# A change to a kernel

A Trainium2 kernel in raw Bass. Each change is traced through the code before it is run; then its result is given, and at the end why.

## The inputs

From the reference program:

~~~python
D_MODEL = 1024
BATCH = 1
SEQ = 256
DEPTH = 2
HEAD_DIM = 64
MOBA_HEADS = 8
DSA_HEADS = 8
MOBA_BLOCK = 256
MOBA_TOPK = 3
MOBA_QCHUNK = 32
DSA_TOPK = 256
DSA_QBLOCK = 128
IDX_HEADS = 4
IDX_DIM = 64
REL_BUCKETS = 32
REL_MAX_DIST = 1024
MLA_HEADS = 16
MLA_Q_RANK = 384
MLA_KV_RANK = 256
MLA_NOPE = 64
MLA_ROPE = 32
MLA_V = 64
MLA_QK = MLA_NOPE + MLA_ROPE
MLA_QBLOCK = 128
ROPE_BASE = 10000.0
D_FF_DENSE = 2816
N_EXPERTS = 8
TOP_K = 2
D_FF_EXPERT = 3584
EPS = 1e-6
EVEN_IN_SIZES = [MOBA_HEADS * HEAD_DIM] * 3 + [DSA_HEADS * HEAD_DIM] * 3 + [IDX_HEADS * IDX_DIM, IDX_DIM, IDX_HEADS]
D_IN_EVEN = sum(EVEN_IN_SIZES)
ODD_IN_SIZES = [MLA_Q_RANK, MLA_KV_RANK, MLA_ROPE]
D_IN_ODD = sum(ODD_IN_SIZES)
kernel_name = "hybrid_moba_dsa_mla_moe"
_drawn_inputs = setup_inputs
def setup_inputs(seed: int = 0) -> dict:
    key = jax.random.key(seed)
    ks = iter(jax.random.split(key, 40))
    f32 = jnp.float32
    def w(shape, fan_in):
        return jax.random.normal(next(ks), shape, f32) * (fan_in ** -0.5)
    def gain(shape):
        return 1.0 + 0.1 * jax.random.normal(next(ks), shape, f32)
    NE = (DEPTH + 1) // 2
    NO = DEPTH // 2
    return {
        "x": jax.random.normal(next(ks), (BATCH, SEQ, D_MODEL), f32),
        "rel_bias": 0.5 * jax.random.normal(next(ks), (REL_BUCKETS, MOBA_HEADS + DSA_HEADS), f32),
        "mix_norm_e": gain((NE, D_MODEL)),
        "w_in_e": w((NE, D_MODEL, D_IN_EVEN), D_MODEL),
        "moba_q_norm": gain((NE, HEAD_DIM)),
        "moba_k_norm": gain((NE, HEAD_DIM)),
        "dsa_q_norm": gain((NE, HEAD_DIM)),
        "dsa_k_norm": gain((NE, HEAD_DIM)),
        "w_out_e": w((NE, (MOBA_HEADS + DSA_HEADS) * HEAD_DIM, D_MODEL), (MOBA_HEADS + DSA_HEADS) * HEAD_DIM),
        "ffn_norm_e": gain((NE, D_MODEL)),
        "w_gate_e": w((NE, D_MODEL, D_FF_DENSE), D_MODEL),
        "w_up_e": w((NE, D_MODEL, D_FF_DENSE), D_MODEL),
        "w_down_e": w((NE, D_FF_DENSE, D_MODEL), D_FF_DENSE),
        "mix_norm_o": gain((NO, D_MODEL)),
        "w_in_o": w((NO, D_MODEL, D_IN_ODD), D_MODEL),
        "q_a_norm": gain((NO, MLA_Q_RANK)),
        "kv_a_norm": gain((NO, MLA_KV_RANK)),
        "w_uq": w((NO, MLA_Q_RANK, MLA_HEADS * MLA_QK), MLA_Q_RANK),
        "w_ukv": w((NO, MLA_KV_RANK, MLA_HEADS * (MLA_NOPE + MLA_V)), MLA_KV_RANK),
        "mla_q_norm": gain((NO, MLA_QK)),
        "mla_k_norm": gain((NO, MLA_QK)),
        "w_out_o": w((NO, MLA_HEADS * MLA_V, D_MODEL), MLA_HEADS * MLA_V),
        "ffn_norm_o": gain((NO, D_MODEL)),
        "w_router": w((NO, D_MODEL, N_EXPERTS), D_MODEL),
        "b_router": 0.01 * jax.random.normal(next(ks), (NO, N_EXPERTS), f32),
        "w_gate_o": w((NO, N_EXPERTS, D_MODEL, D_FF_EXPERT), D_MODEL),
        "w_up_o": w((NO, N_EXPERTS, D_MODEL, D_FF_EXPERT), D_MODEL),
        "w_down_o": w((NO, N_EXPERTS, D_FF_EXPERT, D_MODEL), D_FF_EXPERT),
    }
def setup_inputs(seed=0):
    import zlib
    import numpy as np
    out = dict(_drawn_inputs(seed))
    spreads = {}
    factors = {}
    for name, (base, spread) in spreads.items():
        noise = np.random.default_rng([zlib.crc32(name.encode()), seed]).standard_normal(out[name].shape)
        drawn = base * np.exp(spread * noise) if base else spread * noise
        out[name] = __import__('jax').numpy.asarray(drawn.astype(out[name].dtype))
    for name, factor in factors.items():
        out[name] = (out[name] * factor).astype(out[name].dtype)
    return out
~~~

## The kernel

This version passes the check below. Parts that the changes do not touch are left out, as marked.

~~~python
import concourse.bass as bass
from concourse import mybir
from contextlib import ExitStack
P = 128
S = 256
TT = S // P
D = 1024
DC = D // P
HD = 64
NH = 16
IDXH = 4
BUCKETS = 32
# ... lines 13 to 15 left out
NE = 8
# ... lines 17 to 20 left out
TAKEN = -3e38
K_ID, K_IOTA, K_TRI, K_ONES = 0, 128, 256, 384
K_MASK = 512
K_COS, K_SIN = 896, 928
K_LOW = 960
K_ALL = 1024
LOG = 384
# ... lines 28 to 31 left out
NT = 512
# ... lines 33 to 55 left out
LG0 = 5
GH = NH // GROUPS
def hybrid_trunk(nc, x, rel_bias, mix_norm_e, w_in_e, moba_q_norm, moba_k_norm, dsa_q_norm,
# ... lines 59 to 70 left out
    IN_TILES = [(6 * NT, IDXW)] + [(n * NT, NT) for n in range(6)]
    IN_TURN = [0, 1, 2, None, 3, 4, None]
    C_IN = plan([rows(w_in_e, kh * 512, 4, c, n) for c, n in IN_TILES for kh in range(2)])
    C_OUTE = plan([rows(w_out_e, kh * 512, 4, n * NT, NT) for kh in range(2) for n in range(2)])
# ... lines 75 to 85 left out
    with ExitStack() as ctx:
        sems = {}
        def sem(name):
            if name not in sems:
                sems[name] = ctx.enter_context(nc.semaphore(name))
            return sems[name]
# ... lines 92 to 100 left out
        a_hi = sb("a_hi", [P, DC, S], f32r)
# ... lines 102 to 107 left out
        nm = sb("nm", [P, 2 * NH, 4])
# ... lines 109 to 114 left out
        ident = cst[:, K_ID:K_ID + P]
# ... lines 116 to 130 left out
        brev, z = place(z, "brev", [P, NH, S])
# ... lines 132 to 135 left out
        pT, _ = place(z2, "pT", [P, 2, LOG])
# ... lines 137 to 142 left out
        dmask, z1 = place(z1, "dmask", [P, LOG])
        mix_hi, z2 = place(z1, "mix_hi", [P, DC // 2, S], f32r)
# ... lines 145 to 168 left out
        EB = FFE // P - DC
# ... lines 170 to 173 left out
        sge, z = place(z, "sge", [P, 4, NT])
# ... lines 175 to 185 left out
        xT, z1 = place(z + 2 * EW, "xT", [P, DC, S])
        ffg, _ = place(z1, "ffg", [P, D])
        junk, _ = place(z2, "junk", [P, TT, NT])
        xe = nc.alloc_sbuf_tensor_at("xe", [P, DC, X_CAP], f32, offset=a_hi_at)
        back_l = nc.alloc_sbuf_tensor_at("back_l", [P, L_TILES, S], f32, offset=a_hi_at + 4 * DC * X_CAP)
        xpick = cst[:, K_MASK:K_MASK + TT * X_CAP].rearrange("p (t s) -> p t s", t=TT)
        rt_last = nm[:, :, :].rearrange("p a b -> p (a b)")
        wr = cst[:, K_COS:K_COS + DC * NE].rearrange("p (k n) -> p k n", k=DC)
        PS = ctx.enter_context(nc.psum_tensor("PS", [P, 8, NT], f32))
# ... lines 195 to 224 left out
        LAST_AT = NT + D
# ... lines 226 to 233 left out
        def e_block(f, low=False):
            if f < EB:
                return (e_lo0 if low else e_hi0)[:, f, :]
            return (a_lo if low else a_hi)[:, f - EB, P:2 * P]
        def e_four(t_tile, b, low=False):
            f = 16 * t_tile + 4 * b
            if f < EB:
                return (e_lo0 if low else e_hi0)[:, f:f + 4, :]
            return (a_lo if low else a_hi)[:, f - EB:f - EB + 4, P:2 * P]
# ... lines 243 to 254 left out
        def ups_at(u):
            return 8 * (u // 2) + 8 if u < FE_TILES - 1 else SPARE_DOWN
        def units(k, done, late):
            return [u for u in range(FE_TILES) if done(u) + late + u % 2 == k]
        M_SPARE = C_MOE + PAIRS * PAIR_CHUNKS
        F_SPARE = [16 * len(range(i, C_MOE, RAW)) for i in range(RAW)]
        H_SPARE, L_SPARE = H_MOE, L_MOE
# ... lines 262 to 267 stand in the diff
        def turn_group_bank(h):
            return (2 if h >= GH * (GROUPS - 1) else 6) + h % 2
        def turn_bank(m, half):
            return (4, 6, 4, 0, 2)[m] + half
        N_GAINS = 5
        NQ = NT // 2
        LAST_QUARTERS, ROUTE_BANK = (2, 0), 4
# ... lines 275 to 277 left out
        def _(sp):
            for c, src in enumerate(chunks):
                if c < 2:
                    cols = slice(c * NT, (c + 1) * NT)
# ... lines 282 to 292 left out
            def expert_chunk(p, k, e):
# ... lines 294 to 303 left out
                dst = place_of(n).rearrange("p (a n) -> p a n", a=1)
                if n == LAST:
                    sp.dma_start(dst[:, :, 0:LAST_AT], src[:, :, 0:LAST_AT]).then_inc(landed(n)[0], 16)
                    sp.dma_start(dst[:, :, LAST_AT:EW], src[:, :, LAST_AT:EW]).then_inc(sem("last_full"), 16)
                else:
                    sp.dma_start(dst, src).then_inc(landed(n)[0], 16)
# ... lines 310 to 314 left out
            for n in range(E_PLACES - 1):
                if n == 2:
                    sp.wait_ge(sem("at_olo"), NH)
# ... lines 318 to 328 left out
            def spare_chunk(i, k, e):
# ... lines 330 to 334 left out
                elif k < SPARE_DOWN:
                    w = (w_gate_o, w_up_o)[k // 2 % 2]
                    src = w[0][bass.ds(e, 1), (k % 2) * 512:(k % 2) * 512 + 512, FFE - NT:FFE]
# ... lines 338 to 367 left out
        def _(act):
            nsplit = [0]
            def split(c):
# ... lines 371 to 378 left out
                nc.scalar.activation(w_r[:, hi_slot(c), 0:n], raw[:, c % RAW, 0:n], ACT.Copy).then_inc(hi_done, 1)
            def split_to(c):
                while nsplit[0] < c:
                    split(nsplit[0])
            def norm_evac(q, half):
                for c in (2 * half, 2 * half + 1):
                    act.wait_ge(sem("norm_t"), 4 * q + c + 1)
                    for d in range(2):
                        dc = 2 * c + d
                        nc.scalar.activation(a_hi[:, dc, :], PS[:, 4 + c, d * S:(d + 1) * S], ACT.Copy,
                                             scale=gain[:, 8 * q + dc:8 * q + dc + 1]).then_inc(sem("norm_hi"), 1)
            def norm_squares(q, half):
# ... lines 391 to 394 left out
                cols = slice(half * NT, (half + 1) * NT)
# ... lines 396 to 398 left out
            def norm_root(q):
                act.wait_ge(sem("norm_ms"), q + 1)
                nc.scalar.activation(nst[:, q, 8:10], nst[:, q, 6:8], ACT.Sqrt).then_inc(sem("norm_rt"), 1)
            def spare_root(q):
                nc.scalar.activation(nst[:, q, 12:13], nst[:, q, 12:13], ACT.Sqrt)
            def pair_step(s):
# ... lines 405 to 418 stand in the diff
                    nc.scalar.activation(logits_of(h)[:, 0:P], logits_of(h)[:, 0:P], ACT.Exp,
                                         bias=nm[:, h, 0:1], accum_out=rs[:, h, 0:1]).then_inc(sem("at_exp"), 1)
                    nc.scalar.activation(logits_of(h)[:, P:LOG], logits_of(h)[:, P:LOG], ACT.Exp,
                                         bias=nm[:, h, 1:2], accum_out=rs[:, h, 1:2]).then_inc(sem("at_exp"), 1)
            def heads(h0, n, logits, probs_t):
                for s in range(n + 4):
                    if 3 <= s <= n + 2:
                        h = h0 + s - 3
                        act.wait_ge(sem("at_tr"), h + 1)
                        if h - h0 >= 4:
                            act.wait_ge(sem("at_pv"), h - 3)
                        nc.scalar.activation(probs_t[:, h % 4, :], PS[:, 6 + h % 2, 0:LOG], ACT.Copy)\
                            .then_inc(sem("at_pt"), 1)
                    if s < n:
                        h = h0 + s
                        act.wait_ge(sem("at_max"), h + 1)
                        nc.scalar.activation(logits[:, h % 4, 0:P], logits[:, h % 4, 0:P], ACT.Exp,
                                             bias=nm[:, h, 0:1], accum_out=rs[:, h, 0:1]).then_inc(sem("at_exp"), 1)
                        nc.scalar.activation(logits[:, h % 4, P:LOG], logits[:, h % 4, P:LOG], ACT.Exp,
                                             bias=nm[:, h, 1:2], accum_out=rs[:, h, 1:2]).then_inc(sem("at_exp"), 1)
                    if s >= 4 and (h0 + s - 4) % 2:
                        h = h0 + s - 4
                        act.wait_ge(sem("at_pv"), h + 1)
                        nc.scalar.activation(a_hi[:, h // 2 % 8, :], PS[:, h // 2 % 2, 0:S], ACT.Copy)\
# ... lines 443 to 447 left out
            act.dma_start(ident, consts[:, K_ID:K_ID + P]).then_inc(sem("id_in"), 16)
# ... lines 449 to 464 left out
            def qk_evac(m):
                for half in range(2):
# ... lines 467 to 469 left out
                    if m == 0:
                        if half == 0:
                            ins = nc.scalar.activation(iqT[:, :, :], src, ACT.Copy)
                        else:
                            ins = nc.scalar.activation(ikT[:, :], PS[:, bank, 0:S], ACT.Copy)
                    else:
                        pair, is_k = (m - 1) // 2, (m - 1) % 2
                        dst = (qT0, kT0)[is_k][:, 4 * pair + 2 * half:4 * pair + 2 * half + 2, :]
                        g = G_HEAD + m - 1 if is_k else G_ROWS + m - 1
                        ins = nc.scalar.activation(dst, src, ACT.Copy, scale=gain[:, g:g + 1])
                    ins.then_inc(sem("qk_evac"), 1)
            def squares(n):
                m = IN_TURN[n]
                act.wait_ge(mm_done, C_IN + 2 * n + 2)
# ... lines 484 to 495 left out
            split_to(C_IN + 6)
# ... lines 497 to 499 left out
            split_to(C_IN + 7)
            index_relu(0)
            index_relu(1)
            split_to(C_IN + 8)
            squares(2)
            index_relu(2)
            index_relu(3)
            root(2)
            act.wait_ge(sem("gain_set"), 1)
# ... lines 509 to 543 stand in the diff
            norm_evac(1, 0)
            norm_squares(1, 0)
            split_to(C_FF + 2)
            norm_evac(1, 1)
            norm_squares(1, 1)
            norm_root(1)
            def ff_evac(j):
                for k in range(FB0[j], FB0[j + 1]):
                    act.wait_ge(sem("ff_tr"), k + 1)
                    nc.scalar.activation(act_hi[:, 2 * k:2 * k + 2, :],
                                         PS[:, 4 + k % 4, :].rearrange("p (d t) -> p d t", d=2), ACT.Copy)\
# ... lines 555 to 579 left out
            def lat_evac(ds):
                for d in ds:
                    bank, off = ((4, 0), (4, S), (5, 0), (6, 0), (6, S))[d]
                    act.wait_ge(sem("lat_tr"), bank - 3)
                    nc.scalar.activation(latT[:, d, :], PS[:, bank, off:off + S], ACT.Copy,
# ... lines 585 to 605 left out
            def group_evac(g, half):
                for h in range(GH * g + 2 * half, GH * g + 2 * half + 2):
                    act.wait_ge(sem("grp_tr"), h + 1)
                    for s, col in enumerate((G_ROWS + 4, G_MLA + 1)):
                        nc.scalar.activation(qkT[0:QKD, h, s * S:(s + 1) * S], PS[0:QKD, turn_group_bank(h), s * S:(s + 1) * S],
                                             ACT.Copy, scale=gain[0:QKD, col:col + 1]).then_inc(sem("grp_ev"), 1)
            for g in range(GROUPS):
# ... lines 613 to 624 left out
                nc.scalar.activation(v1[:, :, g * GH * 64:(g + 1) * GH * 64].rearrange("p t (h n) -> p t h n", h=GH),
                                     kv[:, :, :, 64:128], ACT.Copy).then_inc(sem("v_read"), 1)
# ... lines 627 to 638 left out
            def turned(c, n):
                act.wait_ge(sem("norm_t"), 12 + c + 1)
                nc.scalar.activation(xT[:, 2 * c:2 * c + n, :], PS[:, 4 + c, 0:n * S].rearrange("p (d t) -> p d t", d=n),
                                     ACT.Copy).then_inc(sem("xt_act"), 1)
            def quarter_squares(q, t):
                act.wait_ge(sem("resid"), 6 + q)
                cols = slice(NT + q * NQ, NT + (q + 1) * NQ)
                dst = nst[:, 3, 2 + t:3 + t] if q else st[:, 2 + t:3 + t]
                nc.scalar.activation(junk[:, t, 0:NQ], X[:, t, cols], ACT.Square, accum_out=dst).then_inc(sem("norm_ss"), 1)
# ... lines 648 to 655 left out
            def gathered(p):
                for i in (0, 2):
                    act.wait_ge(sem("moe_gath"), 3 * p + i + 1)
                    a, b = GATHERED[i]
                    nc.scalar.activation(xe[:, a:b, :], PS[:, GATHER[i], 0:(b - a) * X_CAP].rearrange("p (d t) -> p d t", d=b - a),
                                         ACT.Copy).then_inc(sem("x_act"), 1)
# ... lines 662 to 664 left out
            def large_turned(p, j):
                act.wait_ge(sem("l_tr"), 3 * p + j + 1)
                nc.scalar.activation(e_l[:, j, :], two_banks(LARGE_UP[j]), ACT.Copy).then_inc(sem("l_ev"), 1)
# ... lines 668 to 670 left out
            def small_turned(p, j):
                act.wait_ge(sem("s_tr"), 2 * p + j + 1)
                nc.scalar.activation(e_s[:, j, :], two_banks(SMALL_UP[j]), ACT.Copy).then_inc(sem("s_ev"), 1)
            def large_result(p):
                act.wait_ge(mm_done, C_MOE + p * PAIR_CHUNKS + SMALL_DOWNS)
                for j in range(L_TILES):
                    nc.scalar.activation(y_l[:, j, :], PS[:, LARGE_DOWN[j], 0:YC], ACT.Copy).then_inc(sem("l_y"), 1)
            def small_result(p):
                act.wait_ge(mm_done, C_MOE + (p + 1) * PAIR_CHUNKS)
                nc.scalar.activation(y_s[:, 0, :], PS[:, SMALL_DOWN[0], 0:YC], ACT.Copy).then_inc(sem("s_y0"), 1)
# ... lines 681 to 695 left out
            def spare(i):
                for k in range(SPARE_CHUNKS):
                    act.wait_ge(raw_full[k % RAW], F_SPARE[k % RAW] + 16 * (k // RAW + 1) + i * (16 * SPARE_CHUNKS // RAW))
                    act.wait_ge(mm_done, M_SPARE + k - STG + 1 + i * SPARE_CHUNKS)
                    nc.scalar.activation(w_r[:, RAW + k % STG, :], raw[:, k % RAW, :], ACT.Copy).then_inc(hi_done, 1)
# ... lines 701 to 718 left out
                nc.scalar.activation(y_hi[:, :].rearrange("p (a n) -> p a n", a=2), PS[:, 0:2, :], ACT.Copy,
# ... lines 720 to 752 left out
        def _(dve):
            steps = [0]
            def step(ins):
                steps[0] += 1
                ins.then_inc(sem("dve_step"), 1)
                dve.wait_ge(sem("dve_step"), steps[0])
            nsplit = [0]
            def split(c):
# ... lines 761 to 763 left out
                if c == C_ROUTE:
                    dve.wait_ge(raw_full[c % RAW], 16 * (c // RAW + 1))
                    nc.vector.tensor_tensor(wr, raw[:, c % RAW, 0:n].rearrange("p (k n) -> p k n", k=DC),
                                            gain[:, G_FFN_O:G_FFN_O + DC].unsqueeze(2).to_broadcast([P, DC, NE]),
# ... lines 768 to 772 left out
                nc.vector.tensor_tensor(w_r[:, c % RAW, 0:n], raw[:, c % RAW, 0:n], w_r[:, hi_slot(c), 0:n],
                                        ALU.subtract).then_inc(lo_done, 1)
            def split_to(c):
                while nsplit[0] < c:
                    split(nsplit[0])
            def first_gain():
                dve.wait_ge(sem("gain0_tr"), 1)
                nc.vector.tensor_copy(gain[:, 0:DC], PS[:, 0, 0:DC]).then_inc(sem("gain0_copy"), 1)
            def gains():
                dve.wait_ge(sem("gain_tr"), 1)
                nc.vector.tensor_copy(gain[:, DC:G_ROWS], PS[:, 2, DC:G_ROWS]).then_inc(sem("gain_copy"), 1)
# ... lines 784 to 789 left out
            def norm_split(q, half):
                for c in (2 * half, 2 * half + 1):
                    dve.wait_ge(sem("norm_hi"), 8 * q + 2 * c + 2)
                    for d in range(2):
                        dc = 2 * c + d
                        nc.vector.scalar_tensor_tensor(out=a_lo[:, dc, :], in0=PS[:, 4 + c, d * S:(d + 1) * S],
                                                       scalar=gain[:, 8 * q + dc:8 * q + dc + 1],
                                                       in1=a_hi[:, dc, :].bitcast(f32), op0=ALU.mult,
                                                       op1=ALU.subtract).then_inc(sem("norm_lo"), 1)
# ... lines 799 to 805 left out
                step(nc.vector.tensor_scalar(nst[:, q, 13:15], nst[:, q, 6:8], EPS, None, ALU.mult))
                dve.wait_ge(sem("norm_rt"), q + 1)
                nc.vector.reciprocal(nst[:, q, 10:12], nst[:, q, 8:10]).then_inc(sem("norm_rc"), 1)
                dve.wait_ge(sem("norm_rc"), q + 1)
            def token_scale(q, shape):
                r = nst[:, q, 10:12]
                while len(r.shape) < len(shape):
                    r = r.unsqueeze(len(r.shape))
                return r.to_broadcast(shape)
            def pair_logits(s):
                for h in (2 * s, 2 * s + 1):
                    dve.wait_ge(sem("at_qk"), h + 1)
                    if h >= LG0:
                        dve.wait_ge(sem("at_tr"), h - LG0 + 1)
                    bank = PS[:, 4 + h % 2, :]
                    for t, (a, b) in enumerate(((0, P), (P, LOG))):
                        out, top = logits_of(h)[:, a:b], nm[:, h, 2 + t:3 + t]
                        if h >= 8:
                            ins = nc.vector.tensor_tensor(out, bank[:, a:b], brev[:, h, 0:b - a][:, ::-1], ALU.add)
                        else:
                            ins = nc.vector.tensor_tensor_reduce(out, bank[:, a:b], brev[:, h, 0:b - a][:, ::-1],
                                                                 1.0, TAKEN, ALU.add, ALU.max, top)
                    ins.then_inc(sem("at_add"), 1)
                    dve.wait_ge(sem("at_add"), h + 1)
                    if h >= 8:
                        for t, (a, b) in enumerate(((0, P), (P, LOG))):
                            out, top = logits_of(h)[:, a:b], nm[:, h, 2 + t:3 + t]
                            ins = nc.vector.tensor_tensor_reduce(out, out, dmask[:, a:b], 1.0, TAKEN, ALU.add, ALU.max, top)
                        step(ins)
                    nc.vector.tensor_scalar(nm[:, h, 0:2], nm[:, h, 2:4], -1.0, None, ALU.mult).then_inc(sem("at_max"), 1)
            def pair_norm(s):
                for h in (2 * s, 2 * s + 1):
                    dve.wait_ge(sem("at_exp"), 2 * h + 2)
                    nc.vector.reciprocal(rs[:, h, 2:4], rs[:, h, 0:2]).then_inc(sem("at_rcp"), 1)
                    dve.wait_ge(sem("at_rcp"), h + 1)
                    nc.vector.tensor_scalar(logits_of(h)[:, 0:P], logits_of(h)[:, 0:P], rs[:, h, 2:3], None, ALU.mult)\
                        .then_inc(sem("at_norm0"), 1)
# ... lines 843 to 849 stand in the diff
                        h = h0 + s
                        dve.wait_ge(sem("at_qk"), h + 1)
                        if h >= 4:
                            dve.wait_ge(sem("at_tr"), h - 3)
                        bank = PS[:, 4 + h % 2, :]
                        for t, (a, b) in enumerate(((0, P), (P, LOG))):
                            out, top = logits[:, h % 4, a:b], nm[:, h, 2 + t:3 + t]
                            if bias and h >= 8:
                                ins = nc.vector.tensor_tensor(out, bank[:, a:b], brev[:, h, 0:b - a][:, ::-1], ALU.add)
                            else:
                                ins = nc.vector.tensor_tensor_reduce(
                                    out, bank[:, a:b], brev[:, h, 0:b - a][:, ::-1] if bias else mask[:, a:b],
                                    1.0, TAKEN, ALU.add, ALU.max, top)
                        ins.then_inc(sem("at_add"), 1)
                        dve.wait_ge(sem("at_add"), h + 1)
                        if bias and h >= 8:
                            for t, (a, b) in enumerate(((0, P), (P, LOG))):
                                out, top = logits[:, h % 4, a:b], nm[:, h, 2 + t:3 + t]
                                ins = nc.vector.tensor_tensor_reduce(out, out, dmask[:, a:b], 1.0, TAKEN, ALU.add, ALU.max, top)
                            step(ins)
                        nc.vector.tensor_scalar(nm[:, h, 0:2], nm[:, h, 2:4], -1.0, None, ALU.mult).then_inc(sem("at_max"), 1)
# ... lines 871 to 877 left out
                    if s >= 5 and (h0 + s - 5) % 2:
                        h = h0 + s - 5
                        dve.wait_ge(sem("at_ohi"), h // 2 + 1)
                        nc.vector.tensor_tensor(a_lo[:, h // 2 % 8, :], PS[:, h // 2 % 2, 0:S], a_hi[:, h // 2 % 8, :],
                                                ALU.subtract).then_inc(sem("at_olo"), 1)
# ... lines 883 to 898 left out
            def top_rounds(r0, r1):
                for r in range(r0, r1):
                    nc.vector.max(top8[:, 0:8], score[:, 0:P])
                    step(nc.vector.max(top8[:, 8:16], score[:, P:LOG]))
                    nc.vector.match_replace(score[:, 0:P], top8[:, 0:8], score[:, 0:P], TAKEN)
                    step(nc.vector.match_replace(score[:, P:LOG], top8[:, 8:16], score[:, P:LOG], TAKEN))
            def pair_of(n):
                return PS[:, 2 * (n % 2):2 * (n % 2) + 2, :]
            def index_tile():
                dve.wait_ge(mm_done, C_IN + 2)
# ... lines 909 to 916 left out
            def value_tile(n):
                dve.wait_ge(mm_done, C_IN + 2 * n + 2)
                nc.vector.tensor_tensor(v0[:, :, (n // 6) * NT:(n // 6 + 1) * NT], pair_of(n), token_scale(0, [P, TT, NT]),
# ... lines 920 to 930 left out
            def normal_tile(n):
                m = IN_TURN[n]
                dve.wait_ge(sem("qk_rt"), m)
                step(nc.vector.reciprocal(st[:, 48:64], st[:, 64:80]))
                if m >= 3:
                    dve.wait_ge(sem("qk_tr"), 2 * (m - 1))
                nc.vector.tensor_tensor(qn[:, m % 2, :, :].rearrange("p t (h d) -> p t h d", d=HD),
                                        pair_of(n).rearrange("p t (h d) -> p t h d", d=HD),
                                        st[:, 48:64].rearrange("p (t h) -> p t h", t=TT).unsqueeze(3).to_broadcast([P, TT, 8, HD]),
                                        ALU.mult).then_inc(sem("tile_read"), 1)
            def index_score(h):
                dve.wait_ge(sem("idx_relu"), h + 1)
                for t, (a, b) in enumerate(((0, P), (P, LOG))):
# ... lines 944 to 949 left out
            split_to(C_IN + 4)
            index_tile()
            split_to(C_IN + 6)
            mean_squares(1)
            normal_tile(1)
            split_to(C_IN + 7)
# ... lines 956 to 958 left out
            split_to(C_IN + 8)
            mean_squares(2)
            index_score(2)
            index_score(3)
            dve.wait_ge(sem("idx_acc"), 2 * IDXH)
            normal_tile(2)
            split_to(C_IN + 9)
            top_rounds(0, 2)
            split_to(C_IN + 10)
# ... lines 968 to 1010 stand in the diff
            def residual(n, result):
                half = X[:, :, n * NT:(n + 1) * NT]
                nc.vector.tensor_tensor(half, half, result, ALU.add).then_inc(sem("resid"), 1)
            def residuals(q, c_out):
                split_to(c_out + 3)
                dve.wait_ge(mm_done, c_out + 2 + (q == 1))
# ... lines 1017 to 1025 left out
            residuals(1, C_OUTE)
            def ff_evac(j):
                for k in range(FB0[j], FB0[j + 1]):
                    dve.wait_ge(sem("ff_hi"), k + 1)
                    nc.vector.tensor_tensor(act_lo[:, 2 * k:2 * k + 2, :],
                                            PS[:, 4 + k % 4, :].rearrange("p (d t) -> p d t", d=2),
                                            act_hi[:, 2 * k:2 * k + 2, :], ALU.subtract).then_inc(sem("ff_lo"), 1)
# ... lines 1033 to 1079 left out
            for b, at in enumerate((K_COS, K_SIN)):
# ... lines 1081 to 1089 left out
            nc.vector.tensor_tensor(kpe[:, :, 0:16], rk2[0][:, :, 0:16], rk2[1][:, :, 16:32], ALU.subtract)
# ... lines 1091 to 1209 left out
            low = cst[:, K_LOW:K_LOW + NE * NE].rearrange("p (e f) -> p e f", e=NE).unsqueeze(1).to_broadcast(wide)
# ... lines 1211 to 1347 left out
            def spare(i):
                picks(i + NE, "spare_pick")
                gated_picks(pickg, i + NE, i, P, "spare_pickg")
                for k in range(SPARE_CHUNKS):
                    dve.wait_ge(hi_done, H_SPARE + k + 1 + i * SPARE_CHUNKS)
                    nc.vector.tensor_tensor(w_r[:, k % RAW, :], raw[:, k % RAW, :], w_r[:, RAW + k % STG, :],
                                            ALU.subtract).then_inc(lo_done, 1)
                    if k == 3:
                        for h in range(2):
                            dve.wait_ge(sem("spare_xhi"), 2 * i + h + 1)
                            nc.vector.tensor_tensor(a_lo[:, 4 * h:4 * h + 4, 0:P],
                                                    PS[:, 4 + h, :].rearrange("p (d t) -> p d t", d=4),
                                                    a_hi[:, 4 * h:4 * h + 4, 0:P], ALU.subtract).then_inc(sem("spare_xlo"), 1)
# ... lines 1361 to 1367 left out
                    for j in units(k, ups_at, 7):
                        dve.wait_ge(sem("spare_high"), j + 1 + i * FE_TILES)
                        nc.vector.tensor_tensor(e_four(0, j, True),
                                                PS[:, 6 + j % 2, :].rearrange("p (d t) -> p d t", d=4),
                                                e_four(0, j), ALU.subtract).then_inc(sem("spare_low"), 1)
# ... lines 1373 to 1378 left out
                nc.vector.scalar_tensor_tensor(out=y_lo[:, :].rearrange("p (a n) -> p a n", a=2),
                                               in0=PS[:, 0:2, :], scalar=st[:, 90:91],
                                               in1=y_hi[:, :].bitcast(f32).rearrange("p (a n) -> p a n", a=2),
                                               op0=ALU.mult, op1=ALU.subtract).then_inc(sem("spare_ylo"), 1)
# ... lines 1383 to 1419 left out
        def _(pool):
            def heads(h0, n, logits):
                for h in range(h0, h0 + n):
# ... lines 1423 to 1426 left out
                    row = logits_of(h) if h < NH else logits[:, h % 4, :]
                    nc.gpsimd.tensor_scalar(row[:, P:LOG], row[:, P:LOG], rs[:, h, 3:4], None,
                                            ALU.mult).then_inc(sem("at_norm"), 1)
            for m, src in enumerate((mla_q_norm, mla_k_norm)):
                pool.dma_start(grow[G_MLA + m:G_MLA + m + 1, :].rearrange("r (a n) -> r a n", a=2),
                               src[:, 0:64].unsqueeze(1).to_broadcast([1, 2, 64])).then_inc(sem("rows_in"), 16)
            for m, src in enumerate((moba_q_norm, moba_k_norm, dsa_q_norm, dsa_k_norm)):
# ... lines 1434 to 1438 left out
            with nc.allow_non_contiguous_dma(reason="a window of the table for each partition"):
                pool.dma_start(brev[:, :, :], bass.AP(bias_dram, 0, [[1, P], [LOG, NH], [1, S]]))\
# ... lines 1441 to 1448 left out
        def _(pe):
            def high(dst, xh, xl, wh, first):
                nc.tensor.matmul(dst, xh, wh, start=first, stop=False)
                nc.tensor.matmul(dst, xl, wh, start=False, stop=False)
            def low(dst, xh, wl, last):
                return nc.tensor.matmul(dst, xh, wl, start=False, stop=last)
# ... lines 1455 to 1459 left out
            def part(c, first, last, k0, kn, n, bank, xh=a_hi, xl=a_lo, norm=None, amid=None):
                def body(hi, lo, low_ready):
                    for t in range(TT):
                        for k in range(kn):
# ... lines 1464 to 1466 left out
                            high(PS[:, bank + t, 0:n], xh[:, kk, t * P:(t + 1) * P], xl[:, kk, t * P:(t + 1) * P],
# ... lines 1468 to 1470 left out
                        for k in range(kn):
                            ins = low(PS[:, bank + t, 0:n], xh[:, k0 + k, t * P:(t + 1) * P], lo[:, k, :], last and k == kn - 1)
# ... lines 1473 to 1476 left out
            def project(c0, nchunks, kn, n, bank, xh=a_hi, xl=a_lo, x0=0, norm=None):
                for q in range(nchunks):
                    part(c0 + q, q == 0, q == nchunks - 1, x0 + q * kn, kn, n, bank, xh, xl, norm)
            def norm_turn(q, half):
# ... lines 1481 to 1484 left out
                for c in (2 * half, 2 * half + 1):
                    for d in range(2):
                        for t in range(TT):
                            dc = 2 * c + d
                            ins = nc.tensor.transpose(PS[:, 4 + c, d * S + t * P:d * S + (t + 1) * P],
                                                      X[:, t, dc * P:(dc + 1) * P], ident)
                    ins.then_inc(sem("norm_t"), 1)
            def pair_mix(p):
                pe.wait_ge(sem("at_pt"), 2 * p + 2)
                if p % 4 == 0:
# ... lines 1495 to 1501 stand in the diff
                for r in range(2):
                    nc.tensor.matmul(dst[r][:, P:S], v[r][:, 1, :], pT[:, r, S:LOG], start=False, stop=True)\
                        .then_inc(sem("at_pv"), 1)
# ... lines 1505 to 1514 stand in the diff
                    pair_mix(s - 3)
                if 2 <= s < NH // 2 + 2:
                    head_turn(2 * s - 4)
                if s < NH // 2:
                    if s >= 1:
                        pe.wait_ge(sem("at_add"), 2 * s)
                    q = [qT0[HD * r:HD * r + HD, s, :] for r in range(2)]
                    k = [kT0[HD * r:HD * r + HD, s, :] for r in range(2)]
                    for r in range(2):
                        nc.tensor.matmul(PS[:, 4 + r, 0:P], q[r][:, 0:P], k[r][:, 0:P], start=True, stop=True)
                    for r in range(2):
                        nc.tensor.matmul(PS[:, 4 + r, P:LOG], q[r][:, P:S], k[r], start=True, stop=True)\
                            .then_inc(sem("at_qk"), 1)
                if 2 <= s < NH // 2 + 2:
                    head_turn(2 * s - 3)
            def heads(h0, n, q_of, k_of, v_of, probs_t):
                for s in range(n + 4):
                    if s < n:
                        h = h0 + s
                        pe.wait_ge(sem("grp_ev"), 2 * (s + 1))
                        if h >= 2:
                            pe.wait_ge(sem("at_add"), h - 1)
                        bank = PS[:, 4 + h % 2, :]
                        nc.tensor.matmul(bank[:, 0:P], q_of(h, 0), k_of(h)[:, 0:P], start=True, stop=True)
                        nc.tensor.matmul(bank[:, P:LOG], q_of(h, 1), k_of(h), start=True, stop=True).then_inc(sem("at_qk"), 1)
                    if 3 <= s <= n + 2:
                        h = h0 + s - 3
                        pe.wait_ge(sem("at_norm0"), h + 1)
                        pe.wait_ge(sem("at_norm"), h + 1)
                        if s == 3:
                            pe.wait_ge(sem("grp_ev"), 2 * GH * (GROUPS - 1))
                        if h >= 2:
                            pe.wait_ge(sem("at_pt"), h - 1)
                        lgb = (lg if h < NH else lg1)
                        for k in range(3):
                            ins = nc.tensor.transpose(PS[:, 6 + h % 2, k * P:(k + 1) * P], lgb[:, h % 4, k * P:(k + 1) * P], ident)
                        ins.then_inc(sem("at_tr"), 1)
                    if s >= 5 and s % 2:
                        h = h0 + s - 4
                        pe.wait_ge(sem("at_pt"), h + 1)
                        pe.wait_ge(sem("at_olo"), h // 2 - 1)
                        if s == 5:
                            pe.wait_ge(sem("item_read"), 2 * GROUPS - 1)
                        dst = [PS[64 * r:64 * r + 64, h // 2 % 2, 0:S] for r in range(2)]
                        for r in range(2):
                            nc.tensor.matmul(dst[r], v_of(h - 1 + r, 0), probs_t[:, (h - 1 + r) % 4, 0:S], start=True, stop=False)
                        for r in range(2):
                            nc.tensor.matmul(dst[r][:, P:S], v_of(h - 1 + r, 1), probs_t[:, (h - 1 + r) % 4, S:LOG],
# ... lines 1563 to 1572 left out
            nc.tensor.transpose(PS[:, 0, 0:DC], grow[0:DC, :], cst[0:DC, K_ID:K_ID + DC]).then_inc(sem("gain0_tr"), 1)
# ... lines 1574 to 1579 left out
            def turn_heads(m):
# ... lines 1581 to 1583 left out
                for half in range(2):
                    bank = turn_bank(m, half)
                    for d in range(2 if (m or half == 0) else 1):
                        for t in range(TT):
                            f = (2 * half + d) * P
                            src = qn[:, m % 2, t, f:f + P] if m else idxn[:, t, f:f + P]
                            ins = nc.tensor.transpose(PS[:, bank, d * S + t * P:d * S + (t + 1) * P], src, ident)
# ... lines 1591 to 1595 left out
            def tile(n, kh, amid=None):
# ... lines 1597 to 1605 left out
                part(C_IN + 2 * n + kh, kh == 0, kh == 1, 4 * kh, 4, IN_TILES[n][1], 2 * (n % 2), norm=0, amid=amid)
# ... lines 1607 to 1637 left out
            pair_step(0)
            tile(4, 1)
            pair_step(1)
            tile(5, 0)
            pair_step(2)
            tile(5, 1)
            turn_after(4)
            pair_step(3)
            tile(6, 0, lambda: turn_after(5))
            pe.wait_ge(sem("qk_evac"), 10)
            pair_step(4)
            tile(6, 1, lambda: pair_step(5))
            pair_step(6)
            def out_piece(n, dc):
                c = C_OUTE + n + 2 * (dc // 4)
                if dc % 4 == 0:
                    pe.wait_ge(hi_done, c + 1)
                    pe.wait_ge(lo_done, c + 1)
                pe.wait_ge(sem("at_olo"), dc + 1)
                hi = w_r[:, hi_slot(c), 0:4 * NT].rearrange("p (k n) -> p k n", k=4)
                lo = w_r[:, c % RAW, 0:4 * NT].rearrange("p (k n) -> p k n", k=4)
                mix = (mix_hi, mix_lo) if dc < 4 else (a_hi, a_lo)
                for t in range(TT):
                    xh, xl = mix[0][:, dc, t * P:(t + 1) * P], mix[1][:, dc, t * P:(t + 1) * P]
                    high(PS[:, 2 * n + t, :], xh, xl, hi[:, dc % 4, :], dc == 0)
                    ins = low(PS[:, 2 * n + t, :], xh, lo[:, dc % 4, :], dc == DC - 1)
                return ins
            pe.wait_ge(sem("tile_read"), 7)
            out_piece(0, 0)
            out_piece(0, 1)
            pair_step(7)
            out_piece(0, 2)
            out_piece(0, 3).then_inc(mm_done, 1)
            pair_step(8)
            out_piece(1, 0)
            out_piece(1, 1)
            pair_step(9)
            out_piece(1, 2)
            out_piece(1, 3).then_inc(mm_done, 1)
            pair_step(10)
            for dc in range(4, DC):
                ins = out_piece(0, dc)
            ins.then_inc(mm_done, 1)
            out_piece(1, 4)
            out_piece(1, 5)
            norm_turn(1, 0)
            out_piece(1, 6)
            out_piece(1, 7).then_inc(mm_done, 1)
            def turn_ff(j):
                pe.wait_ge(sem("up_read"), j + 1)
                for k in range(FB0[j], FB0[j + 1]):
                    if k >= 4:
                        pe.wait_ge(sem("ff_lo"), k - 3)
                    for d in range(2):
                        for t in range(TT):
                            f = (2 * (k - FB0[j]) + d) * P
                            ins = nc.tensor.transpose(PS[:, 4 + k % 4, d * S + t * P:d * S + (t + 1) * P],
                                                      hn[:, j % 2, t, f:f + P], ident)
# ... lines 1696 to 1707 left out
            for q in range(FFD // 256):
                pe.wait_ge(sem("ff_lo"), q + 1)
                def body(hi, lo, low_ready):
                    for half in range(2):
                        cols = slice(half * NT, (half + 1) * NT)
                        if half and q == 0:
                            pe.wait_ge(sem("up_read"), FF_TILES)
                        for t in range(TT):
                            for k in range(2):
                                f = 2 * q + k
                                high(PS[:, 2 * half + t, :], act_hi[:, f, t * P:(t + 1) * P], act_lo[:, f, t * P:(t + 1) * P],
# ... lines 1719 to 1723 left out
                        for t in range(TT):
                            for k in range(2):
                                f = 2 * q + k
                                ins = low(PS[:, 2 * half + t, :], act_hi[:, f, t * P:(t + 1) * P], lo[:, k, cols],
# ... lines 1728 to 1737 left out
            def turn_lat(ds):
                for d in ds:
                    bank, off = ((4, 0), (4, S), (5, 0), (6, 0), (6, S))[d]
                    for t in range(TT):
                        ins = nc.tensor.transpose(PS[:, bank, off + t * P:off + (t + 1) * P], latn[:, t, d * P:(d + 1) * P], ident)
# ... lines 1743 to 1760 left out
            def turn_group(g, half):
                pe.wait_ge(sem("grp_qk"), g + 1)
                for h in range(GH * g + 2 * half, GH * g + 2 * half + 2):
                    if h >= 2:
                        pe.wait_ge(sem("grp_ev"), 2 * (h - 1))
                    for s in range(2):
                        for t in range(TT):
                            ins = nc.tensor.transpose(PS[0:QKD, turn_group_bank(h), s * S + t * P:s * S + (t + 1) * P],
                                                      qk[:, g % 2, (s * TT + t) * GH + h % GH, :], ident)
# ... lines 1770 to 1790 left out
            pe.wait_ge(sem("at_olo"), NH)
# ... lines 1792 to 2167 left out
~~~

## The check

Each version is built for the chip and then run in the instruction-level simulator with its race detector on. The run must end, and the outputs must be finite and agree with the reference within bounds. A version can fail by a data race, a semaphore race, a deadlock, NaN or inf, wrong values, a read of memory that it has not written, or a refusal by the build. The simulator fills memory that was never written with NaN and refuses most reads of bytes that still belong to an earlier tile. The race detector takes semaphore waits and drains, with what follows from them, as order. Queue order serves between TensorE's matmuls and transposes, except in the row-tile case below; on another engine it does not order a compute instruction's write after an earlier compute instruction's read, whatever the distance. It also counts as data races, when nothing orders them, two engines on one PSUM bank and 32-partition quadrant, reads included; two matmuls from different row tiles of one tiling mode into one bank and quadrant; and two Pool instructions in which different Q7 cores both read or both write the same 16 partitions, the cores being counted from each operand's start partition. A wait on an engine's compute instruction covers its earlier compute instructions. Most reads of SBUF or PSUM bytes last written under another tensor's name are refused, padding included.

## Change 1, to the kernel above

~~~diff
--- before.py
+++ after.py
@@ -262,6 +262,9 @@
         SPARE_BACK = (6, 7, 4, 5)
         def logits_of(h):
             return lg[:, h % LG0, :] if h % LG0 < 4 else lg_last[:, :]
+        MIX = NT - S
+        def turned_head(h, c0, n):
+            return PS[:, 6:8, :].rearrange("p b n -> p (b n)")[:, h % 2 * LOG + c0:h % 2 * LOG + c0 + n]
         TURN_AT, EVAC_AT, LAST_TURNS, LAST_EVACS = 1, 0, (4, 6), (5, 7)
         TURN_DVE = (0, 1, 2)
         FFG_AT = 8
@@ -405,14 +408,14 @@
                 if s >= 3:
                     p = s - 3
                     act.wait_ge(sem("at_pv"), 2 * p + 2)
-                    nc.scalar.activation(mix_hi[:, p, :] if p < 4 else a_hi[:, p, :], PS[:, 7, 0:S], ACT.Copy)\
+                    nc.scalar.activation(mix_hi[:, p, :] if p < 4 else a_hi[:, p, :], PS[:, 7, MIX:MIX + S], ACT.Copy)\
                         .then_inc(sem("at_ohi"), 1)
                 if 2 <= s < NH // 2 + 2:
                     for h in (2 * s - 4, 2 * s - 3):
                         act.wait_ge(sem("at_tr"), h + 1)
                         if h >= 2:
                             act.wait_ge(sem("at_pv"), h - 1)
-                        nc.scalar.activation(pT[:, h % 2, :], PS[:, 6, 0:LOG], ACT.Copy).then_inc(sem("at_pt"), 1)
+                        nc.scalar.activation(pT[:, h % 2, :], turned_head(h, 0, LOG), ACT.Copy).then_inc(sem("at_pt"), 1)
             def pair_exp(s):
                 for h in (2 * s, 2 * s + 1):
                     act.wait_ge(sem("at_max"), h + 1)
@@ -509,35 +512,35 @@
             qk_evac(1)
             split_to(C_IN + 10)
             qk_evac(2)
-            split_to(C_IN + 11)
+            split_to(C_IN + 12)
             pair_exp(0)
-            split_to(C_IN + 12)
+            split_to(C_IN + 13)
             squares(4)
             pair_exp(1)
             root(4)
-            split_to(C_IN + 13)
+            split_to(C_IN + 14)
             pair_step(2)
             pair_exp(2)
-            split_to(C_IN + 14)
+            split_to(C_OUTE + 1)
             squares(5)
             qk_evac(3)
             pair_step(3)
             root(5)
             pair_exp(3)
-            split_to(C_OUTE + 1)
+            split_to(C_OUTE + 2)
             qk_evac(4)
             pair_step(4)
+            split_to(C_OUTE + 3)
             pair_exp(4)
-            for s in (5, 6):
-                pair_step(s)
-                pair_exp(s)
-            split_to(C_OUTE + 2)
+            pair_step(5)
+            split_to(C_OUTE + 4)
+            pair_exp(5)
+            pair_step(6)
+            pair_exp(6)
             pair_step(7)
+            pair_step(8)
             pair_exp(7)
-            pair_step(8)
-            split_to(C_OUTE + 3)
             pair_step(9)
-            split_to(C_OUTE + 4)
             pair_step(10)
             spare_root(1)
             split_to(C_FF + 1)
@@ -843,7 +846,7 @@
             def pair_low(p):
                 dve.wait_ge(sem("at_ohi"), p + 1)
                 high, low = (mix_hi, mix_lo) if p < 4 else (a_hi, a_lo)
-                nc.vector.tensor_tensor(low[:, p, :], PS[:, 7, 0:S], high[:, p, :], ALU.subtract).then_inc(sem("at_olo"), 1)
+                nc.vector.tensor_tensor(low[:, p, :], PS[:, 7, MIX:MIX + S], high[:, p, :], ALU.subtract).then_inc(sem("at_olo"), 1)
             def heads(h0, n, logits, bias):
                 for s in range(n + 5):
                     if s < n:
@@ -968,43 +971,45 @@
             top_rounds(2, 4)
             value_tile(3)
             split_to(C_IN + 11)
-            top_rounds(4, 5)
             dve.wait_ge(sem("bias_in"), 16)
             pair_logits(0)
+            top_rounds(4, 5)
             split_to(C_IN + 12)
-            top_rounds(5, 6)
+            pair_norm(0)
             pair_logits(1)
             mean_squares(4)
-            pair_norm(0)
-            normal_tile(4)
+            top_rounds(5, 6)
+            pair_norm(1)
             split_to(C_IN + 13)
             pair_logits(2)
-            pair_norm(1)
+            normal_tile(4)
             top_rounds(6, 7)
             split_to(C_IN + 14)
+            pair_norm(2)
             mean_squares(5)
+            pair_logits(3)
             pair_low(0)
-            pair_norm(2)
-            pair_logits(3)
             normal_tile(5)
+            pair_norm(3)
             split_to(C_OUTE + 1)
             top_rounds(7, 8)
             step(nc.vector.tensor_scalar(dmask[:, :], score[:, :], TAKEN / 2, MASKED, ALU.is_gt, ALU.mult))
-            for s in (4, 5):
-                pair_low(s - 3)
-                pair_norm(s - 1)
-                pair_logits(s)
+            pair_low(1)
+            pair_logits(4)
+            split_to(C_OUTE + 2)
+            pair_low(2)
+            pair_norm(4)
+            pair_logits(5)
             value_tile(6)
             pair_low(3)
             pair_norm(5)
             pair_logits(6)
-            split_to(C_OUTE + 2)
+            split_to(C_OUTE + 3)
+            pair_norm(6)
             pair_low(4)
-            pair_norm(6)
             pair_logits(7)
             pair_low(5)
             pair_norm(7)
-            split_to(C_OUTE + 3)
             pair_low(6)
             split_to(C_OUTE + 4)
             pair_low(7)
@@ -1495,7 +1500,7 @@
                     pe.wait_ge(sem("tile_read"), 4 if p == 0 else 7)
                 if p >= 1:
                     pe.wait_ge(sem("at_olo"), p)
-                dst = [PS[64 * r:64 * r + 64, 7, 0:S] for r in range(2)]
+                dst = [PS[64 * r:64 * r + 64, 7, MIX:MIX + S] for r in range(2)]
                 v = [v0[:, :, (2 * p + r) * HD:(2 * p + r + 1) * HD] for r in range(2)]
                 for r in range(2):
                     nc.tensor.matmul(dst[r], v[r][:, 0, :], pT[:, r, 0:S], start=True, stop=False)
@@ -1505,10 +1510,10 @@
             def head_turn(h):
                 pe.wait_ge(sem("at_norm0"), h + 1)
                 pe.wait_ge(sem("at_norm"), h + 1)
-                if h >= 1:
-                    pe.wait_ge(sem("at_pt"), h)
+                if h >= 2:
+                    pe.wait_ge(sem("at_pt"), h - 1)
                 for k in range(3):
-                    ins = nc.tensor.transpose(PS[:, 6, k * P:(k + 1) * P], logits_of(h)[:, k * P:(k + 1) * P], ident)
+                    ins = nc.tensor.transpose(turned_head(h, k * P, P), logits_of(h)[:, k * P:(k + 1) * P], ident)
                 ins.then_inc(sem("at_tr"), 1)
             def pair_step(s):
                 if s >= 3:
~~~

### Trace

1. The diff, in order.
 - Helpers: `MIX = NT - S` = 256. `turned_head(h, c0, n)` flattens PSUM banks 6 and 7 into 1024 columns and starts at `h % 2 * 384 + c0`.
 - ACT `pair_step`: the mix copy reads bank 7 columns 256..511 instead of 0..255; the turned-head copy reads `turned_head(h, 0, LOG)` instead of bank 6 columns 0..383.
 - ACT main sequence: `split_to`, `pair_exp` and `pair_step` calls are moved among each other.
 - DVE `pair_low`: reads bank 7 from column 256.
 - DVE main sequence: `pair_norm`, `pair_logits`, `normal_tile`, `top_rounds`, `pair_low` and `split_to` calls are moved.
 - PE `pair_mix`: `dst` moves to bank 7 columns 256..511.
 - PE `head_turn`: transposes go to `turned_head(h, k * P, P)`; the wait `at_pt >= h` becomes `at_pt >= h - 1`, only for h >= 2.

2. Layout of the new areas. Even h: columns 0..383, all in bank 6. Odd h: columns 384..767, that is bank 6 columns 384..511 and bank 7 columns 0..255. The mix holds bank 7 columns 256..511. No two areas share a byte.
 The three odd pieces are 384..511, 512..639 and 640..767, so no transpose crosses a bank edge. The ACT copy of an odd head does cross one, as a read. The Trainium skill's advanced-details page says that one instruction can read several PSUM banks on trn2. The operands are legal.

3. Accumulation bits. Does `start=True` in `pair_mix`, now beside odd-head data in bank 7, spoil anything? It clears bits over the bank, not data. The transposes are complete single writes, and TensorE issues both r groups of the mix without a transpose among them. Values are not disturbed by the bits.

4. Byte reuse with two slots. `head_turn(h)` overwrites the area of head h-2, whose copy is number h-1 on `at_pt`. `pe.wait_ge(sem("at_pt"), h - 1)` covers exactly that: h=2 waits for 1, h=3 for 2, h=15 for 14. At byte level the relaxed wait is sufficient.

5. By bank, is it still sufficient? The PSUM page states that engines must be kept apart by bank and quadrant rather than by address, and the checker counts such pairs as races. Heads 0 and 1 both use bank 6 over all 128 partitions.
 PE `pair_step(2)`: `head_turn(0)` transposes to bank 6 columns 0..383 and raises `at_tr` to 1. Next come `pe.wait_ge(sem("at_add"), 4)` and the matmuls into banks 4 and 5. Then `head_turn(1)`: waits `at_norm0 >= 2`, `at_norm >= 2`, and no `at_pt` wait because `if h >= 2:` is false. Its first transpose writes bank 6 columns 384..511.
 ACT `pair_step(2)`: `act.wait_ge(sem("at_tr"), 1)`, then the copy for h=0 reads bank 6 columns 0..383 and raises `at_pt` to 1.
 The ACT read and the PE write of head 1 are therefore in one bank and the same quadrants.

6. Does some other chain order them? `at_add >= 4` comes from DVE `pair_logits(1)`, whose heads 2 and 3 are below LG0 = 5 and so wait on no `at_tr`. `at_norm0 >= 2` comes from DVE `pair_norm(0)`, which waits `at_exp >= 4`, raised by ACT `pair_exp(0)`. On ACT that call stands before `pair_step(2)`, so it says nothing about the copy. `at_norm` comes from Pool; its printed instruction scales `row` by the reciprocal, and its preceding lines 1423-1426 are left out, but it scales SBUF rows and nothing printed links it to `at_pt`. No printed line carries `at_pt` 1 to PE before `head_turn(1)`. The removed wait, `at_pt >= h`, was that order for h=1. The access stays unordered.

7. Middle trip, s=4. `head_turn(4)` waits `at_pt >= 3`; the copy of head 3, number 4, reads bank 6 columns 384..511 and bank 7. Yet before it `pair_mix(1)` waits `at_pt >= 2 * 1 + 2` = 4, so here the even head is ordered after the copy. `head_turn(5)` waits `at_pt >= 4` and not 5, so it can write bank 6 while ACT copies head 4 from bank 6. The fault recurs in each pair, to s=9 with heads 14 and 15.

8. Bank 7, now shared. In `pair_step(3)` PE runs `pair_mix(0)`, raising `at_pv` to 2, then `head_turn(2)`, the logits and `head_turn(3)`. Head 3 writes bank 7 columns 0..255 after `at_norm0 >= 4`, `at_norm >= 4`, `at_pt >= 2`. ACT meanwhile waits `at_pv >= 2` and reads bank 7 columns 256..511 for `at_ohi`, and DVE `pair_low(0)` reads the same columns after `at_ohi >= 1`. `pe.wait_ge(sem("at_olo"), p)` stands only in `pair_mix`, so neither reader is ordered before head 3's transposes. On ACT the copy of an odd head also reads bank 7 while DVE `pair_low` may read it: for s=3, `at_ohi` is followed by copies of heads 2 and 3, with no wait on `at_olo`. More unordered bank pairs.

9. Might the reordering stop the machine earlier? PE `pair_step(2)` needs `pair_norm(0)` and `pair_logits(1)`; DVE runs both ahead of `mean_squares(4)`. `pair_norm(0)` needs ACT `pair_exp(0)`, which needs `pair_logits(0)`, placed earlier. `pair_norm(1)` needs `pair_exp(1)`, itself after `pair_logits(1)` and `squares(4)`. `pair_logits(3)` now precedes `pair_low(0)`: PE `pair_step(3)` needs `at_add >= 6` from `pair_logits(2)`, `at_norm0 >= 4` from `pair_norm(1)`, `at_pt >= 2` from ACT `pair_step(2)`, and `at_olo` is not awaited for p=0. No cycle there. `normal_tile(5)` needs `root(5)`, after ACT `pair_step(3)`, which needs `at_tr >= 4` and `at_pv >= 2`, both available.

10. Later: DVE `pair_low(2)` needs ACT `pair_step(5)`, after `pair_exp(4)`, which needs `pair_logits(4)`, placed ahead of it. PE `pair_step(5)` needs `at_olo >= 2` from `pair_low(1)` and `at_norm0 >= 8` from `pair_norm(3)`, both ahead. Printed waits give no cycle. The waits inside the `split` bodies are left out, so the moved splits cannot be fully closed.

11. Weighing. No byte is overwritten too soon, and no printed cycle appears. The bank sharing is met first at `head_turn(1)` against the ACT copy of head 0 in bank 6, then in bank 7 among PE, ACT and DVE. It needs only missing order. A data race, as a PSUM bank conflict, is forecast.

Verdict before the run: it fails with a data race (chance of passing: 4 in 100).

### Result

The version failed with a data race.

~~~text
PsumBankConflict: PSUM bank conflict (core 0): Activation READ(PS) and the earlier PE WRITE(PS) both use PSUM bank 6, partitions 0-31, and nothing orders them: the earlier instruction is PE instruction #329 and engine Activation is only synchronized with PE instructions through #324.
Prior Instruction I-4539 :  PE Matmult wait:S[at_norm]>=2 out=[dt.float32@PS_set+3456:[[4096, 128], [1, 128]]] in=[dt.float32@cst_set:[[1024, 128], [1, 128]], dt.float32@lg_59_set+384:[[1536, 128], [1, 128]]] start_tensor_calc=True stop_tensor_calc=True is_transpose=True tile_size=(128, 128) tile_position=(0, 0) 
Current Instruction I-1502 : ACT Activation wait:S[at_tr]>=1 out=[dt.float32@pT_60_set:[[768, 128], [1, 384]]] in=[dt.float32@PS_set+3072:[[4096, 128], [1, 384]], 0, 1, 0] func=ActivationFunctionType.Copy  update:S[at_pt]++1
~~~

## Why change 1 failed

Another version passed the same check. Against the failing version (the hunks that bear on the fault; 4 others are left out):

~~~diff
--- before.py
+++ after.py
@@ -262,9 +262,10 @@
         SPARE_BACK = (6, 7, 4, 5)
         def logits_of(h):
             return lg[:, h % LG0, :] if h % LG0 < 4 else lg_last[:, :]
-        MIX = NT - S
-        def turned_head(h, c0, n):
-            return PS[:, 6:8, :].rearrange("p b n -> p (b n)")[:, h % 2 * LOG + c0:h % 2 * LOG + c0 + n]
+        def turned_bank_of(h):
+            return 6 if h == 3 else 6 + h % 2
+        def mix_bank(p):
+            return (7, 2, 3, 2, 3, 2, 4, 5)[p]
         TURN_AT, EVAC_AT, LAST_TURNS, LAST_EVACS = 1, 0, (4, 6), (5, 7)
         TURN_DVE = (0, 1, 2)
         FFG_AT = 8
@@ -408,14 +409,14 @@
                 if s >= 3:
                     p = s - 3
                     act.wait_ge(sem("at_pv"), 2 * p + 2)
-                    nc.scalar.activation(mix_hi[:, p, :] if p < 4 else a_hi[:, p, :], PS[:, 7, MIX:MIX + S], ACT.Copy)\
+                    nc.scalar.activation(mix_hi[:, p, :] if p < 4 else a_hi[:, p, :], PS[:, mix_bank(p), 0:S], ACT.Copy)\
                         .then_inc(sem("at_ohi"), 1)
                 if 2 <= s < NH // 2 + 2:
                     for h in (2 * s - 4, 2 * s - 3):
                         act.wait_ge(sem("at_tr"), h + 1)
                         if h >= 2:
                             act.wait_ge(sem("at_pv"), h - 1)
-                        nc.scalar.activation(pT[:, h % 2, :], turned_head(h, 0, LOG), ACT.Copy).then_inc(sem("at_pt"), 1)
+                        nc.scalar.activation(pT[:, h % 2, :], PS[:, turned_bank_of(h), 0:LOG], ACT.Copy).then_inc(sem("at_pt"), 1)
             def pair_exp(s):
                 for h in (2 * s, 2 * s + 1):
                     act.wait_ge(sem("at_max"), h + 1)
@@ -846,7 +849,7 @@
             def pair_low(p):
                 dve.wait_ge(sem("at_ohi"), p + 1)
                 high, low = (mix_hi, mix_lo) if p < 4 else (a_hi, a_lo)
-                nc.vector.tensor_tensor(low[:, p, :], PS[:, 7, MIX:MIX + S], high[:, p, :], ALU.subtract).then_inc(sem("at_olo"), 1)
+                nc.vector.tensor_tensor(low[:, p, :], PS[:, mix_bank(p), 0:S], high[:, p, :], ALU.subtract).then_inc(sem("at_olo"), 1)
             def heads(h0, n, logits, bias):
                 for s in range(n + 5):
                     if s < n:
@@ -1498,9 +1502,11 @@
                 pe.wait_ge(sem("at_pt"), 2 * p + 2)
                 if p % 4 == 0:
                     pe.wait_ge(sem("tile_read"), 4 if p == 0 else 7)
-                if p >= 1:
-                    pe.wait_ge(sem("at_olo"), p)
-                dst = [PS[64 * r:64 * r + 64, 7, MIX:MIX + S] for r in range(2)]
+                if 3 <= p < 6:
+                    pe.wait_ge(sem("at_olo"), p - 1)
+                if p >= 6:
+                    pe.wait_ge(sem("at_add"), p + 9)
+                dst = [PS[64 * r:64 * r + 64, mix_bank(p), 0:S] for r in range(2)]
                 v = [v0[:, :, (2 * p + r) * HD:(2 * p + r + 1) * HD] for r in range(2)]
                 for r in range(2):
                     nc.tensor.matmul(dst[r], v[r][:, 0, :], pT[:, r, 0:S], start=True, stop=False)
@@ -1511,9 +1517,11 @@
                 pe.wait_ge(sem("at_norm0"), h + 1)
                 pe.wait_ge(sem("at_norm"), h + 1)
                 if h >= 2:
-                    pe.wait_ge(sem("at_pt"), h - 1)
+                    pe.wait_ge(sem("at_pt"), max(i for i in range(h) if turned_bank_of(i) == turned_bank_of(h)) + 1)
+                if h == 5:
+                    pe.wait_ge(sem("at_olo"), 1)
                 for k in range(3):
-                    ins = nc.tensor.transpose(turned_head(h, k * P, P), logits_of(h)[:, k * P:(k + 1) * P], ident)
+                    ins = nc.tensor.transpose(PS[:, turned_bank_of(h), k * P:(k + 1) * P], logits_of(h)[:, k * P:(k + 1) * P], ident)
                 ins.then_inc(sem("at_tr"), 1)
             def pair_step(s):
                 if s >= 3:
~~~

Under change 1, `turned_head(h, c0, n)` places head 0 at flat columns 0..383 and head 1 at 384..767, so head 1's first 128-column transpose lies in bank 6 with head 0. `head_turn` dropped the wait `at_pt >= h` in favour of `at_pt >= h - 1` for h >= 2, so head 1 waits on no copy.

The message shows the pair: PE write at `PS_set+3456` = 6 * 512 + 384, carrying `S[at_norm]>=2`; Activation read at `PS_set+3072`, 384 columns, carrying `S[at_tr]>=1`. Activation is synchronized through #324, likely head 0's last transpose; the four logits matmuls fit between it and #329. The bytes are disjoint. The deciding rule is the PSUM page's, which the check also counts: separate engines by bank and quadrant, not by address.

In the kernel before the change, bank 6 was shared too, but `pe.wait_ge(sem("at_pt"), h)` protected it.

The repair cures it: `turned_bank_of(h)` gives head 1 bank 7, and `head_turn` waits for the copy of the latest earlier head in the same bank.

A chip would be harmed where the accesses overlap: the skill page says it raises `PSUM_COLLISION` and the reads return wrong data. Not run.

The trace in hindsight. Steps 5 and 6 decided it: they name head 1's first transpose against the copy of head 0 in bank 6, the pair in the message. Step 6 rested partly on left-out Pool lines; the message settles that nothing there orders the pair. Step 10's doubt about the left-out `split` bodies stays open, since the run stopped first. The second fault, in step 8 (bank 7 shared by the mix and odd heads), was not reached by the run. The passing version lacks it: `mix_bank(p)` uses bank 7 only for p = 0, head 3 goes to bank 6, and head 5 waits `at_olo >= 1`.

To carry over. When a change packs two buffers into PSUM by columns and relaxes a wait to match the bytes, recheck each access on one engine against each access on another, reads included, by bank and quadrant, beginning with the first trip, where the wait may be skipped.
